# A change to a kernel

A Trainium2 kernel in raw Bass. Each change is traced through the code before it is run; then its result is given, and at the end why.

## The inputs

From the reference program:

~~~python
D_MODEL = 2048
BATCH = 1
SEQ = 256
DEPTH = 1
CHUNK = 64
D_MIX = D_MODEL
N_GROUPS = 4
GROUP_W = D_MIX // N_GROUPS
HEAD_DIM = 64
A_HEADS = GROUP_W // HEAD_DIM
A_HEAD_DIM = HEAD_DIM
A_LORA_W = 64
A_LORA_A = 64
A_LORA_G = 128
A_GN_EPS = A_HEAD_DIM * 1e-5
B_HEADS = GROUP_W // HEAD_DIM
B_HEAD_DIM = HEAD_DIM
IDX_HEADS = 4
IDX_DIM = 64
TOPK_MAX = 256
Q_BLOCK = 128
C_HEADS = GROUP_W // HEAD_DIM
C_HEAD_DIM = HEAD_DIM
LEFT_CHUNKS = 8
REL_CLIP = 256
D_HEADS = GROUP_W // HEAD_DIM
D_KEY_DIM = HEAD_DIM // 2
D_VAL_DIM = HEAD_DIM
RET_GN_EPS = 1e-5
D_FF = 256 * ((8 * D_MODEL // 3 + 255) // 256)
CONV_W = 3
LN_EPS = 1e-5
DEEPNORM_ALPHA = (2 * DEPTH) ** 0.25
DEEPNORM_BETA = (8 * DEPTH) ** -0.25
A_SPLITS = (GROUP_W, GROUP_W, GROUP_W, A_LORA_W, A_LORA_A, A_LORA_G)
B_SPLITS = (GROUP_W, B_HEAD_DIM, B_HEAD_DIM, IDX_HEADS * IDX_DIM, IDX_DIM, IDX_HEADS)
C_SPLITS = (GROUP_W, GROUP_W, GROUP_W)
A_COLS = sum(A_SPLITS)
B_COLS = sum(B_SPLITS)
def setup_inputs(seed: int = 0) -> dict:
    key = jax.random.key(seed)
    ks = iter(jax.random.split(key, 32))
    nrm = lambda shape, scale: jax.random.normal(next(ks), shape, F32) * scale
    L = DEPTH
    return {
        'x': nrm((BATCH, SEQ, D_MODEL), 1.0),
        'c': nrm((BATCH, D_MODEL), 1.0),
        'w_mod': nrm((L, D_MODEL, 6 * D_MODEL), 0.2 * D_MODEL ** -0.5),
        'b_mod': nrm((L, 6 * D_MODEL), 0.01),
        'w_in': nrm((L, D_MODEL, N_IN), D_MODEL ** -0.5),
        'rwkv_mu': jax.random.uniform(next(ks), (L, A_COLS), F32),
        'rwkv_w0': jax.random.uniform(next(ks), (L, GROUP_W), F32, -6.0, 1.0),
        'rwkv_w2': nrm((L, A_LORA_W, GROUP_W), 0.1 * A_LORA_W ** -0.5),
        'rwkv_a0': nrm((L, GROUP_W), 0.1),
        'rwkv_a2': nrm((L, A_LORA_A, GROUP_W), 0.1 * A_LORA_A ** -0.5),
        'rwkv_g2': nrm((L, A_LORA_G, GROUP_W), A_LORA_G ** -0.5),
        'rwkv_kk': 0.85 + nrm((L, GROUP_W), 0.05),
        'rwkv_ka': 1.0 + nrm((L, GROUP_W), 0.05),
        'rwkv_rk': nrm((L, A_HEADS, A_HEAD_DIM), 0.1),
        'rwkv_ln_g': 1.0 + nrm((L, GROUP_W), 0.02),
        'rwkv_ln_b': nrm((L, GROUP_W), 0.02),
        'chunk_rel_bias': nrm((L, C_HEADS, 2 * REL_CLIP + 1), 0.1),
        'w_out': nrm((L, D_MIX, D_MODEL), DEEPNORM_BETA * D_MIX ** -0.5),
        'ln1_g': 1.0 + nrm((L, D_MODEL), 0.02),
        'ln1_b': nrm((L, D_MODEL), 0.02),
        'w_up': nrm((L, D_MODEL, 2 * D_FF), D_MODEL ** -0.5),
        'conv_w': nrm((L, CONV_W, D_FF), CONV_W ** -0.5),
        'conv_b': nrm((L, D_FF), 0.02),
        'w_down': nrm((L, D_FF, D_MODEL), DEEPNORM_BETA * D_FF ** -0.5),
        'ln2_g': 1.0 + nrm((L, D_MODEL), 0.02),
        'ln2_b': nrm((L, D_MODEL), 0.02),
    }
def setup_inputs(seed=0):
    import zlib
    import numpy as np
    out = dict(_drawn_inputs(seed))
    spreads = {}
    factors = {'b_mod': 3.5,
     'rwkv_w2': 8.0,
     'rwkv_a0': 8.0,
     'rwkv_a2': 8.0,
     'rwkv_kk': 8.0,
     'rwkv_ka': 7.767,
     'rwkv_ln_g': 25.128,
     'rwkv_ln_b': 26.469,
     'chunk_rel_bias': 41.836,
     'ln1_g': 2.714,
     'ln1_b': 2.771,
     'conv_b': 8.0,
     'ln2_g': 22.997,
     'ln2_b': 22.07}
    for name, (base, spread) in spreads.items():
        noise = np.random.default_rng([zlib.crc32(name.encode()), seed]).standard_normal(out[name].shape)
        drawn = base * np.exp(spread * noise) if base else spread * noise
        out[name] = jnp.asarray(drawn.astype(out[name].dtype))
    for name, factor in factors.items():
        out[name] = (out[name] * factor).astype(out[name].dtype)
    return out
~~~

## The kernel

This version passes the check below. Parts that the changes do not touch are left out, as marked.

~~~python
import concourse.bass as bass
from concourse import mybir
from contextlib import ExitStack
D, T, P = 2048, 256, 128
KT = D // P
CHUNK, HD = 64, 64
GW = 512
HEADS = GW // HD
D_FF = 256 * ((8 * D // 3 + 255) // 256)
FT = D_FF // P
A_COLS, B_COLS, C_COLS, D_COLS = 3 * GW + 256, GW + 2 * HD + 4 * 64 + 64 + 4, 3 * GW, 2 * 256 + 2 * GW
B0, C0, D0 = A_COLS, A_COLS + B_COLS, A_COLS + B_COLS + C_COLS
# ... lines 13 to 17 left out
TOPK = T // 4
RING = 4
AHEAD = 3
FIRST_RING = 8
N_IN_BLOCKS, N_OUT_BLOCKS, N_UP, N_DOWN_BLOCKS = 12, 4, D_FF // 512, 4
CH_IN = KT // 2
CH_DOWN = FT // 2
ROW1_LAST = RING + 2
N0_OUT = N_IN_BLOCKS * CH_IN - CH_IN // 2
N0_UP = N0_OUT + N_OUT_BLOCKS * CH_IN
N0_DOWN = N0_UP + 2 * N_UP * CH_IN
N_ALL = N0_DOWN + N_DOWN_BLOCKS * CH_DOWN
MOD_W = 1024
MOD_PARTS = 6 * D // MOD_W
MODS_IN = (MOD_PARTS - 2) * KT
MOD_LAPS = 4 * KT // FIRST_RING + (MODS_IN - 4 * KT) // RING
# ... lines 34 to 44 left out
RW = ["turn", "gram"] + [f"{s}{l}" for l in range(1, LEVELS + 1) for s in ("ld", "dx")] + \
# ... lines 46 to 48 left out
UNITS = HEADS // 2
# ... lines 50 to 56 left out
def chunk_at(n):
    g, i = divmod(n, GROUP_CHUNKS)
    if g < GROUPS:
        b = [K_BLOCK, K_BLOCK, LORA, R_BLOCK, R_BLOCK, V_BLOCK, V_BLOCK][i]
        return (b, 4 * g, 4) if b == LORA else (b, 4 * g + 2 * (i in (1, 4, 6)), 2)
    if n < 4 * CH_IN:
        return QI_BLOCK, 4 * (n - GROUPS * GROUP_CHUNKS), 4
    if n < 5 * CH_IN + 4:
        return (4, 2 * (n - 4 * CH_IN), 2) if n < 5 * CH_IN else (5, 4 * (n - 5 * CH_IN), 4)
    b, j = divmod(n + 4, CH_IN)
    return b, 2 * j, 2
DONE_IN = {23: K_BLOCK, 24: LORA, 26: R_BLOCK, 28: V_BLOCK, 32: QI_BLOCK} | \
          {40: 4, 44: 5, 52: 6, 60: 7, 74: 8, 76: 9, 84: 10, 92: 11}
DONE_AT = {b: n for n, b in DONE_IN.items()}
MIXED = {K_BLOCK: 0, LORA: 4, R_BLOCK: 6, V_BLOCK: 10}
EARLY = [10, 14]
ROW1_OUT = RING
SETUP = {(23, 1): "squares", (24, 1): "norms", (26, 0): "lora gates", (25, 0): "inverse", (25, 1): "widen", (26, 1): "spread",
         (29, 1): "lora", (30, 1): "cumulate", (31, 1): "hats", (32, 0): "masks"}
# ... lines 76 to 83 stand in the diff
    return (k // len(RW), RW[k % len(RW)]) if 0 <= k < UNITS * len(RW) else (None, "")
def finish_step(n, half):
    u, stage = rw_stage(n, half)
    if u and stage in FINISH:
        return u - 1, FINISH.index(stage)
    k = 2 * (n - RW_TO) + half
    return (UNITS - 1, k) if 0 <= k < 4 else (None, None)
def mix_step(n, half):
    a = 2 * (n - AT_FROM) + half
    return MIX[a] if 0 <= a < len(MIX) else (None, 0)
def mods_at(n, half):
    if n < RW_FROM:
        return int(n >= FIRST_CHUNKS and half == 1)
# ... lines 97 to 109 stand in the diff
        stage = (k - 2 * RW_FROM) % len(RW)
        free = k < 2 * (RW_FROM - 5) or (3 <= stage <= 12 if k < 2 * RW_TO else k < 2 * AT_FROM + 4)
        if part <= 6 and q >= (part + 1) * KT and free:
            turns[divmod(k, 2)] = part
            part += 1
        q += mods_at(*divmod(k, 2))
    assert part == 7 and q == MODS_IN - KT, (part, q)
    return turns
def step(names, name, u):
    return u * len(names) + names.index(name) + 1
def encoder_layer(nc, x, c, w_mod, b_mod, w_in, rwkv_mu, rwkv_w0, rwkv_w2, rwkv_a0, rwkv_a2, rwkv_g2,
                  rwkv_kk, rwkv_ka, rwkv_rk, rwkv_ln_g, rwkv_ln_b, chunk_rel_bias, w_out, ln1_g, ln1_b,
                  w_up, conv_w, conv_b, w_down, ln2_g, ln2_b, const_f, const_b, out):
    f32, f32r, bf16 = mybir.dt.float32, mybir.dt.float32r, mybir.dt.bfloat16
    ALU, ACT, AX = mybir.AluOpType, mybir.ActivationFunctionType, mybir.AxisListType
# ... lines 125 to 138 left out
    ACC, LATE = sb("ACC", [P, 2, MOD_W], 96), sb("LATE", [P, MOD_W], 139)
# ... lines 140 to 164 left out
    PB, PTB = sb("PB", [P, 2, 384], 147), sb("PTB", [P, 2, 384], 150)
    SC, RL, SEL = sb("SC", [P, 384], 153), sb("RL", [P, 2, T], 154.5), sb("SEL", [P, 384], 156.5, bf16)
    STD, BIA = sb("STD", [P, 2, 384], 157.25), sb("BIA", [P, HEADS, T], 160.25)
# ... lines 168 to 193 left out
    IDENT, ONES, HEADS2, FLIP = cf("ident"), cf("ones"), cf("heads2"), cf("flip")
# ... lines 195 to 205 left out
    with ExitStack() as ctx:
# ... lines 207 to 209 left out
        MM = ctx.enter_context(nc.psum_tensor("M", [P, 4, 512], f32))
        G, M = [GG[:, i, :] for i in range(4)], [MM[:, i, :] for i in range(4)]
        raw_in = [sem(f"raw_in{i}") for i in range(RING)]
        mod_in = [sem(f"mod_in{i}") for i in range(FIRST_RING)]
        hi_done, lo_done = sem("hi_done"), sem("lo_done")
        w_used = sem("w_used")
        evac = [sem("evac_even"), sem("evac_odd")]
        mod_done, mod_sum, mod_col = sem("mod_done"), sem("mod_sum"), sem("mod_col")
# ... lines 218 to 232 left out
        at_s, at_max, at_exp, at_turn, at_pt, at_pv, at_y = (sem("at_" + n) for n in
                                                            ("s", "max", "exp", "turn", "pt", "pv", "y"))
        ret_s, ret_m, ret_pv, ret_y, d_done = (sem("ret_" + n) for n in ("s", "m", "pv", "y", "done"))
        y_pe, y_hi, y_lo = sem("y_pe"), sem("y_hi"), sem("y_lo")
        gb_dve, gb_pe, gb_act = sem("gb_dve"), sem("gb_pe"), sem("gb_act")
# ... lines 238 to 252 left out
        def raw_count(n):
            double = sum(1 for m in range(n % RING, min(n + 1, N0_OUT), RING) if chunk_at(m)[0] == 5)
            return 16 * (n // RING + 1 + double)
        RAW_SHIFT = raw_count(N0_OUT) - 16 * (N0_OUT // RING + 1)
# ... lines 257 to 294 left out
        def _(sp):
# ... lines 296 to 317 left out
            def load_bias():
                sp.wait_ge(a_done, 1)
                sp.dma_start(BIA[:, :, :], bass.AP(tensor=chunk_rel_bias.tensor, offset=129,
                                                   ap=[[1, P], [513, HEADS], [1, T]])).then_inc(bias_in, 16)
            for n in range(N0_OUT):
                b, kt, kts = chunk_at(n)
                if n == 0:
                    sp.wait_ge(mod_done, 10)
                if n >= RING:
                    sp.wait_ge(w_used if n - RING < WHOLE else lo_done, n - RING + 1)
                if n == FIRST_CHUNKS:
                    sp.wait_ge(mod_done, 4 * KT - 4)
# ... lines 330 to 347 left out
                if n == AT_FROM + AHEAD:
                    load_bias()
            with sp.Fori(0, N_OUT_BLOCKS) as b:
                for j in range(CH_IN):
                    sp.wait_ge(lo_done, b * CH_IN + (N0_OUT + j - RING + 1))
                    sp.dma_start(RAW[:, j % RING, :, :], wo[:, 2 * j:2 * j + 2, ds(b * 512, 512)])\
                      .then_inc(raw_in[j % RING], 16)
            with sp.Fori(0, N_UP) as i:
                for j in range(2 * CH_IN):
                    half, jj = divmod(j, CH_IN)
# ... lines 358 to 378 left out
        def _(pool):
# ... lines 380 to 383 left out
            for q in range(4 * KT):
                m, t = divmod(q, KT)
                if q >= FIRST_RING:
                    pool.wait_ge(mod_done, q - FIRST_RING + 1)
# ... lines 388 to 390 left out
            def parts(first, last, turn):
                with pool.Fori(first, last) as m:
                    for t in range(KT):
                        pool.wait_ge(mod_done, m * KT + (turn * KT + t - RING + 1))
# ... lines 395 to 398 left out
            def last_of_in(ts):
                for t in ts:
                    pool.wait_ge(mod_done, 9 * KT + t - RING + 1)
                    pool.dma_start(MODR[:, t % RING, :], wm[:, t, 9 * MOD_W:10 * MOD_W]).then_inc(mod_in[t % RING], 16)
            b_row = lambda at: b_mod[0:1, at * P:at * P + D].rearrange("a (s n) -> a s n", s=2)
            pool.wait_ge(at_y, 2)
# ... lines 405 to 410 left out
            def last_parts(i, ks):
                for k in ks:
                    pool.wait_ge(mod_done, i * 8 + (MODS_IN + k - RING + 1))
# ... lines 414 to 431 left out
            pool.wait_ge(gb_act, 8)
# ... lines 433 to 437 left out
        def _(act):
            def split_hi(n):
                if n < WHOLE or n >= N_ALL:
                    return
                s = n % RING
                act.wait_ge(raw_in[s], raw_count(n))
                if RING <= n < N_ALL - ROW1_LAST + RING:
                    act.wait_ge(w_used, n - RING + 1)
                if n < N0_OUT and chunk_at(n)[0] == 5:
                    act.activation(narrow(WHI, s), narrow(RAW, s), ACT.Copy).then_inc(hi_done, 1)
                else:
                    act.activation(split_weights(n)[0], RAW[:, s, :, :], ACT.Copy).then_inc(hi_done, 1)
# ... lines 450 to 462 left out
            for n in range(AHEAD):
                split_hi(n)
            for kt in range(KT):
                if kt and kt % 4 == 0:
                    for n in range((kt // 4 - 1) * GROUP_CHUNKS, kt // 4 * GROUP_CHUNKS):
                        split_hi(n + AHEAD)
                act.wait_ge(h_new, kt + 1)
                act.activation(HHI[:, kt, :], XT[:, kt, :], ACT.Copy).then_inc(h_hi, 1)
            def evac_in(b):
# ... lines 472 to 486 left out
                elif b == 5:
                    act.activation(DUP[0:64, :, :], IDENT[0:64, 0:64].unsqueeze(1).broadcast_to((64, 2, 64)), ACT.Copy)
# ... lines 489 to 544 left out
            def rwkv(u, stage):
                def pe():
                    act.wait_ge(rw_pe, step(RW, stage, u))
                if stage == "turn":
                    pe()
                    odd = IDENT[:, 1:P:2].rearrange("p (b t) -> p t b", t=2).unsqueeze(2).broadcast_to((P, 2, 4, 32))
# ... lines 551 to 586 left out
                    act.activation(SA[:, :], M[0][:, 0:128], ACT.Copy).then_inc(rw_act, 1)
                elif stage == "y1":
                    pe()
                    act.activation(YA[:, 1, u * P:u * P + 64], M[2][:, 0:64], ACT.Copy)
                    act.activation(YA[:, 1, u * P + 64:(u + 1) * P], M[3][:, 0:64], ACT.Copy).then_inc(rw_act, 1)
            def head_norm(part, y, squares, s, count):
                if part == 0:
                    act.wait_ge(centred, count)
                    act.activation(squares, y, ACT.Square).then_inc(squared, 1)
                else:
                    act.wait_ge(var_sum, count)
                    act.activation(RS[:, s], S2[:, s], ACT.Sqrt).then_inc(std_done, 1)
            def indexer(i):
                act.wait_ge(ix_pe, i + 1)
                if i >= 2:
# ... lines 602 to 610 stand in the diff
                    for t, (a, b) in enumerate([(0, 128), (128, 384)]):
                        k = g * 16 + t * 8 + h
# ... lines 613 to 624 stand in the diff
                    for t in range(2):
                        act.activation(YD[:, t, :], M[2 + t][:, :], ACT.Copy).then_inc(ret_y, 1)
            def norm_d(part, late=False):
                if part == 0 or late:
                    head_norm(part, YD[:, :, :], YSQ[:, :, :], slice(0, 16), UNITS + 1)
            def y_bank(k):
                return G[k % 2] if k < BESIDE else M[k % 2]
            def y_tiles(k):
                act.wait_ge(y_pe, k + 1)
                r = ORDER[k]
                act.activation(HHI[:, 2 * r:2 * r + 2, :], y_bank(k)[:, :], ACT.Copy).then_inc(y_hi, 1)
            due = None, None
            for n in range(FIRST_CHUNKS, N0_OUT):
                for half in range(2):
                    u, f = due
                    if f in (0, 1):
                        head_norm(f, YA[:, :, u * P:(u + 1) * P], YSU[:, :, :], slice(4 * u, 4 * u + 4), u + 1)
                    if half == 1:
                        split_hi(n + AHEAD)
                    u, stage = rw_stage(n, half)
                    kind, a = mix_step(n, half)
                    if (n, half) in SETUP:
                        setup(SETUP[n, half])
                    elif stage:
                        rwkv(u, stage)
                    elif kind == "indexer":
# ... lines 651 to 661 stand in the diff
                    due = finish_step(n, half)
                if n == DONE_AT[5]:
                    act.wait_ge(vw_pe, 1)
                    act.activation(BK[:, :, :], G[3][:, :], ACT.Copy).then_inc(evac[1], 1)
                    turned = G[2][:, :].rearrange("p (w t n) -> p w t n", w=2, t=2)
                    act.activation(BVW[:, :, 0:64], turned[:, 0, :, 64:128], ACT.Copy)
                    act.activation(BVW[:, :, 64:68], turned[:, 1, :, 64:68], ACT.Copy).then_inc(evac[1], 1)
                if n == DONE_AT[10] - 1:
# ... lines 670 to 675 stand in the diff
            for n in range(N0_OUT + 2, N0_OUT + 6):
                split_hi(n + AHEAD)
            y_tiles(6)
            y_tiles(7)
            for i, nb in enumerate((2, 3, 0, 1)):
                act.wait_ge(gb_pe, i + 1)
                act.activation(GB1[:, nb * 512:(nb + 1) * 512], M[nb][:, :], ACT.Identity, bias=ONES[:, 0:1]).then_inc(gb_act, 1)
            for n in range(N0_OUT + 6, N0_UP - AHEAD):
                split_hi(n + AHEAD)
            for t in range(2):
                act.wait_ge(ln_var, t + 1)
                act.activation(MV[:, 4 * t + 2:4 * t + 3], MV[:, 4 * t + 1:4 * t + 2], ACT.Sqrt,
                               bias=EPS[:, 0:1]).then_inc(ln_std, 1)
                if t == 0:
                    for n in range(N0_UP, N0_UP + AHEAD):
                        split_hi(n)
# ... lines 692 to 696 left out
            for r in range(1, 8, 2):
# ... lines 698 to 713 left out
                if kt in EARLY:
                    split_hi(N0_UP + AHEAD + EARLY.index(kt))
# ... lines 716 to 718 left out
            def up_block(i, early=0):
                for j in range(2 * CH_IN):
                    if j >= early:
                        split_hi_at((j + AHEAD) % RING, i * (2 * CH_IN // RING) + (N0_UP + j + AHEAD) // RING,
                                    i * (2 * CH_IN) + (N0_UP + j + AHEAD))
# ... lines 724 to 748 left out
            for n in range(N0_DOWN, N_ALL):
                split_hi(n + AHEAD)
# ... lines 751 to 753 left out
                if n == N0_DOWN + 2:
                    act.wait_ge(w_used, N0_DOWN)
                    for nb in range(4):
                        act.activation(GB2[:, nb * 512:(nb + 1) * 512], G[nb][:, :], ACT.Identity, bias=ONES[:, 0:1]).then_inc(gb_act, 1)
# ... lines 758 to 762 left out
        def _(dve):
# ... lines 764 to 769 left out
            def split_lo(n):
# ... lines 771 to 774 left out
                if n < N0_OUT and chunk_at(n)[0] == 5:
# ... lines 776 to 784 left out
            def mod_add(m, t):
                q = m * KT + t
                s, w, landed = mod_slot(q)
                dve.wait_ge(mod_in[s], landed)
                a, ck = ACC[:, m % 2, :] if m < 9 else LATE[:, :], CC[:, t:t + 1]
                if t == 0:
                    if 2 <= m < 9:
                        dve.wait_ge(mod_sum, m - 1)
                    ins = dve.tensor_scalar(a, w, ck, None, ALU.mult)
                else:
                    dve.wait_ge(mod_done, q)
                    ins = dve.scalar_tensor_tensor(a, w, ck, a, ALU.mult, ALU.add)
                ins.then_inc(mod_done, 1)
            def mod_cols(m):
                dve.wait_ge(mod_sum, m + 1)
                if m < GROUPS:
                    two = lambda a: a[:, 0:32].rearrange("p (s k) -> p s k", s=2)[:, :, 4 * m:4 * m + 4]
                    dve.tensor_tensor(two(MC), M[3][:, 0:8].rearrange("p (s k) -> p s k", s=2), two(BMC), ALU.add)\
                       .then_inc(mod_col, 1)
                    return
                at = slice(8 * m + 16, 8 * m + 24)
                dve.tensor_tensor(MC[:, at], M[3][:, 0:8], BMC[:, at], ALU.add)\
                   .then_inc(mod_col, 1)
# ... lines 808 to 812 left out
            for t in range(KT):
                mod_add(0, t)
# ... lines 815 to 827 left out
            for g in range(GROUPS):
                mod_add(g + 1, 0)
                mod_cols(g)
# ... lines 831 to 833 left out
                mod_add(g + 1, 1)
                for kt in range(4 * g, 4 * g + 4):
                    h_split(kt, 0)
                if g == 0:
                    for n in range(AHEAD):
                        split_lo(n)
                if g < GROUPS - 1:
                    for t in range(MODS_BESIDE_H, KT):
                        mod_add(g + 1, t)
                        if t % 2:
                            split_lo(g * GROUP_CHUNKS + t // 2 - 1 + AHEAD)
# ... lines 845 to 904 left out
            def rwkv(u, stage):
# ... lines 906 to 915 left out
                if stage == "gram":
# ... lines 917 to 921 left out
                    eye = IDENT[:, 0:P:2].rearrange("p (b t) -> p t b", t=2).unsqueeze(2).broadcast_to((P, 2, 4, 32))
# ... lines 923 to 939 left out
                elif stage.startswith("dx"):
# ... lines 941 to 1013 left out
            def indexer(i):
# ... lines 1015 to 1019 left out
                t, h = divmod(i, 4)
                a, w = 128 * t, P * (t + 1)
                sc = SC[:, a:a + w]
                dve.wait_ge(ix_act, i + 1)
                if h:
                    dve.wait_ge(ix_dve, i)
                dve.scalar_tensor_tensor(sc, RL[:, i % 2, 0:w], W4[:, i:i + 1],
                                         sc if h else CBT[:, CB["band"] + a:CB["band"] + a + w],
                                         ALU.mult, ALU.add).then_inc(ix_dve, 1)
            def best_keys(rnd):
                t, r = divmod(rnd, TOPK // 8)
                sc = SC[:, 128 * t:128 * t + P * (t + 1)]
                if r == 0:
                    dve.wait_ge(ix_dve, 4 * t + 4)
                mark(dve.max(T8, sc))
                settle()
                mark(dve.match_replace(sc, T8, sc, TAKEN))
                settle()
# ... lines 1038 to 1055 stand in the diff
                    settle()
                    o = M[3][:, :].rearrange("p (h t n) -> p h t n", h=4, t=2)
                    for t in range(2):
                        ins = dve.tensor_tensor(
                            YG[2 - g][:, t, h0 * HD:(h0 + 4) * HD].rearrange("p (h n) -> p h n", n=HD),
                            o[:, :, t, :], bc(REC[:, 8 * t + h0:8 * t + h0 + 4], (P, 4, HD)), ALU.mult)
                    ins.then_inc(at_y, 1)
            def retention(a):
                for h in range(2 * a, min(2 * a + 2, HEADS)):
                    dve.wait_ge(ret_s, h + 1)
                    if h >= 2:
                        dve.wait_ge(ret_pv, h - 1)
                    dve.tensor_tensor(STD[:, h % 2, :], M[h % 2][:, 0:384], cb("ret", 384), ALU.mult)\
                       .then_inc(ret_m, 1)
            def norm_d(part):
# ... lines 1071 to 1084 left out
            for n in range(FIRST_CHUNKS, N0_OUT):
                for half in range(2):
                    for _ in range(mods_at(n, half)):
                        mod_add(*divmod(q, KT))
                        q += 1
                    ld = rw_stage(n, half)[1].startswith("ld")
                    if half == 1 and not ld:
                        split_lo(n + AHEAD)
                    if last_turn is not None:
                        mod_cols(last_turn)
                    last_turn = turns.get((n, half))
                    u, stage = rw_stage(n, half)
                    kind, a = mix_step(n, half)
                    if (n, half) in SETUP:
                        setup(SETUP[n, half])
                    elif stage:
                        rwkv(u, stage)
                    elif kind == "indexer":
# ... lines 1103 to 1109 stand in the diff
                        norm_d(a)
                    if half == 1 and ld:
                        split_lo(n + AHEAD)
# ... lines 1113 to 1121 stand in the diff
                if n == AT_FROM - 1:
                    gate_a()
                if n + 1 < N0_OUT and n + 1 in DONE_IN:
                    evac_in(DONE_IN[n + 1])
            split_lo(N0_OUT + AHEAD)
            norm_d(1)
            split_lo(N0_OUT + 1 + AHEAD)
            norm_d(2)
            evac_in(N_IN_BLOCKS - 1)
            split_lo(N0_OUT + 2 + AHEAD)
            settle()
            dve.wait_ge(evac[1], EV[11])
            dve.tensor_tensor(YD[:, :, :], YD[:, :, :], DG[:, :, :], ALU.mult).then_inc(d_done, 1)
            dve.wait_ge(brow_in, 16)
            dve.wait_ge(mod_done, MODS_IN - KT)
# ... lines 1137 to 1139 left out
            split_lo(N0_OUT + 3 + AHEAD)
            y_tiles(6)
            y_tiles(7)
            def layer_stats(t):
                dve.bn_aggr(MV[:, 4 * t:4 * t + 2], BST[:, 24 * t:24 * t + 24]).then_inc(ln_var, 1)
            def normalise(t, cols):
                return dve.tensor_scalar(X1[:, t, cols], X1[:, t, cols], MV[:, 4 * t:4 * t + 1],
                                         MV[:, 4 * t + 3:4 * t + 4], ALU.subtract, ALU.mult)
            def row_std(t):
                dve.wait_ge(ln_std, t + 1)
                mean, rstd = MV[:, 4 * t:4 * t + 1], MV[:, 4 * t + 3:4 * t + 4]
                mark(dve.reciprocal(rstd, MV[:, 4 * t + 2:4 * t + 3]))
                settle()
                dve.scalar_tensor_tensor(NMR[:, t:t + 1], mean, -1.0, rstd, ALU.mult, ALU.mult).then_inc(ln_shift, 1)
                if t == 1:
                    normalise(1, slice(0, D // 2)).then_inc(zn_done, 1)
            for b in range(N_OUT_BLOCKS):
# ... lines 1157 to 1169 stand in the diff
                    settle()
                    mark(dve.tensor_tensor(SHB, SHB, MC[:, SH2:SH2 + KT], ALU.add))
                at = slice(b * 512, (b + 1) * 512)
                for t in range(2):
                    if last and t == 0:
                        dve.wait_ge(row0_done, 1)
                    else:
                        dve.wait_ge(w_used, N0_OUT + (b + 1) * CH_IN)
                    mark(dve.tensor_tensor(ZT1[:, :], G[2 * (b % 2) + t][:, :], GB1[:, at], ALU.mult))
                    settle()
                    mark(dve.scalar_tensor_tensor(X1[:, t, at], XR[:, t, at], ALPHA, ZT1[:, :], ALU.mult, ALU.add))
                    settle()
                    dve.bn_stats(BST[:, t * 24 + b * 6:t * 24 + b * 6 + 6], X1[:, t, at]).then_inc(evac[b % 2], 1)
                    if last:
                        dve.wait_ge(evac[0], EV1[0])
# ... lines 1185 to 1227 left out
            def up_block(i, mods, early=0):
                own[0], own[1] = n_own, i * OWN_UP
                for j in range(2 * CH_IN):
                    if j >= early:
                        split_lo_at((j + AHEAD) % RING, i * (2 * CH_IN) + (N0_UP + j + AHEAD))
# ... lines 1233 to 1236 left out
                    if mods and j % 2:
# ... lines 1238 to 1240 left out
                        dve.wait_ge(mod_done, i * 8 + (MODS_IN + k - 9))
                        a = ACC2[k % 2][:, :]
                        dve.scalar_tensor_tensor(a, MODR2[:, k % RING, :], CC4[:, k // 2:k // 2 + 1], a,
                                                 ALU.mult, ALU.add).then_inc(mod_done, 1)
                    if j == 0:
                        if mods:
                            dve.wait_ge(mod_done, i * 8 + (MODS_IN - 8))
# ... lines 1248 to 1301 left out
            for b in range(N_DOWN_BLOCKS):
                for j in range(CH_DOWN):
                    n = N0_DOWN + b * CH_DOWN + j
                    split_lo(n + AHEAD)
# ... lines 1306 to 1313 left out
                if b == 0:
                    dve.wait_ge(gb_act, 8)
# ... lines 1316 to 1348 left out
        def _(pe):
# ... lines 1350 to 1369 left out
            def mod_reduce(acc):
                for q in range(8):
                    ins = mm(M[3][:, q:q + 1], acc[:, q * P:(q + 1) * P], ONES[:, 0:1],
                             start=True, stop=True)
                ins.then_inc(mod_sum, 1)
            pe.wait_ge(cf_in, 16)
            pe.wait_ge(prow_in, 16 * 13)
            for g, n in enumerate((122, 120, 96)):
                pe.transpose(M[g][:, 0:n], PROW[0:n, g, :], IDENT[0:n, 0:n]).then_inc(pcol_pe, 1)
            pe.wait_ge(x_in, 32)
            for r in range(8):
                if r >= 4:
                    pe.wait_ge(xt_act, r - 3)
                for q in range(4):
                    kt, t = 2 * r + q // 2, q % 2
                    ins = pe.transpose(G[r % 4][:, q * P:(q + 1) * P], X0[:, t, kt * P:(kt + 1) * P], IDENT)
                ins.then_inc(xt_pe, 1)
            def first_parts(ms):
                for m in ms:
                    pe.wait_ge(mod_done, (m + 1) * KT)
                    if m:
                        pe.wait_ge(mod_col, m)
                    mod_reduce(ACC[:, m % 2, :])
# ... lines 1393 to 1432 left out
            def setup(what):
# ... lines 1434 to 1464 left out
                elif what == "spread":
                    pe.wait_ge(kn_wide, 1)
                    for i in range(2):
                        for q in range(2):
                            for t in range(2):
                                c = t * 8 + 2 * (2 * i + q)
                                ins = mm(M[3 - i][:, q * T + t * P:q * T + (t + 1) * P],
                                         KWIDE[:, c:c + 2, :].rearrange("p h n -> p (h n)"), IDENT,
                                         start=True, stop=True)
                        ins.then_inc(kn_pe, 1)
            def rwkv(u, stage):
# ... lines 1476 to 1482 left out
                if stage == "turn":
# ... lines 1484 to 1488 left out
                    for q, src in enumerate((BH, KH)):
                        for i in range(2):
                            pe.transpose(M[2][:, (2 * q + i) * P:(2 * q + i + 1) * P], src[:, i * P:(i + 1) * P], IDENT)
                    for i in range(2):
                        pe.transpose(M[3][:, i * P:(i + 1) * P], PA[:, 8 + u, i * P:(i + 1) * P], IDENT)
# ... lines 1494 to 1506 left out
                elif stage.startswith("ld"):
# ... lines 1508 to 1517 left out
                    for q in pieces:
                        a = inv if l == LEVELS else block_half(inv, 1)
                        ins = pe.transpose(turned_bank(l)[:, q * P:(q + 1) * P], a[:, q * P:(q + 1) * P], IDENT)
                    ins.then_inc(rw_flip, 1)
                    return
                elif stage.startswith("dx"):
# ... lines 1524 to 1574 left out
                        mm(M[2 + h][:, 0:64], ET[:, prob(h, 1), :], SA[:, hc])
                        ins = mm(M[2 + h][:, 0:64], FTR[:, prob(h, 1), :],
                                 VTA[:, 1, u * P + h * 64:u * P + h * 64 + 64], stop=True)
                ins.then_inc(rw_pe, 1)
            def gate_a():
                pe.wait_ge(rw_act, UNITS * len(RW_ACT))
                pe.wait_ge(lnab_in, 48)
                for t in range(2):
                    mm(M[t][:, :], PA[:, 13, t * P:(t + 1) * P], G2[:, :], start=True, stop=True).then_inc(a_gate, 1)
            def indexer(i):
                t, h = divmod(i, 4)
                if i == 0:
                    pe.wait_ge(a_done, 1)
                if i >= 2:
                    pe.wait_ge(ix_act, i - 1)
# ... lines 1590 to 1599 stand in the diff
                        pe.wait_ge(ix_act, 8)
                        pe.wait_ge(late_in, 16)
                        pe.wait_ge(bias_in, 16)
                    if g == 1 and h == 0:
                        pe.wait_ge(sel_done, 2)
                    for j in range(2):
                        o = M[j]
                        if g == 1:
                            mm(o[:, 0:384], IDB, SEL[:, :], start=True)
                            mm(o[:, 0:384], cb("slope", i=h + j), cb("dist", 384))
                        else:
                            mm(o[:, 0:384], IDB, cb("band", 384), start=True)
                            mm(o[:, 0:128], BIA[:, h + j, 0:128], FLIP)
                            mm(o[:, 128:256], BIA[:, h + j, 128:256], FLIP)
                            mm(o[:, 256:384], BIA[:, h + j, 0:128], FLIP)
                    kk = 0 if g == 1 else h // 2
                    for j in range(2):
                        mm(M[j][:, 0:128], q_[rows[j], h // 2, 0:128], k_[rows[j], kk, 0:128])
# ... lines 1618 to 1634 stand in the diff
                    vals = [BVW[:, t, 0:64] for t in range(2)] if g == 1 else \
                        [CV[:, t, hh * HD:(hh + 1) * HD] for t in range(2)]
                    o = M[3][:, (hh % 4) * P:(hh % 4 + 1) * P]
                    mm(o[:, 0:64], PTB[:, i % 2, 0:128], vals[0], start=True, stop=True)
                    mm(o[:, 64:128], PTB[:, i % 2, 128:256], vals[0], start=True)
                    mm(o[:, 64:128], PTB[:, i % 2, 256:384], vals[1], stop=True).then_inc(at_pv, 1)
            def retention(a):
                if a == 0:
                    pe.wait_ge(at_exp, 16)
                    pe.wait_ge(at_pt, 16)
                    pe.wait_ge(at_y, 4)
                    pe.wait_ge(evac[0], EV[10])
                    pe.wait_ge(evac[1], EV[9])
                for h in range(2 * a, min(2 * a + 2, HEADS)):
                        if h >= 2:
# ... lines 1650 to 1655 left out
                for hh in range(max(2 * a - 2, 0), 2 * a):
                        pe.wait_ge(ret_m, hh + 1)
                        hc, st = slice(hh * HD, (hh + 1) * HD), STD[:, hh % 2, :]
# ... lines 1659 to 1665 left out
            def y_tiles(k):
# ... lines 1667 to 1672 left out
                if r in (2, 3, 4):
                    pe.wait_ge(at_y, {4: 2, 2: 3, 3: 4}[r])
                for q in range(4):
                    kt, t = 2 * r + q // 2, q % 2
                    y = YG[kt // 4][:, t, (kt % 4) * P:(kt % 4 + 1) * P]
                    ins = pe.transpose(y_bank(k)[:, q * P:(q + 1) * P], y, IDENT)
                ins.then_inc(y_pe, 1)
            turns = mod_turns()
            for n in range(N0_OUT):
                if n <= FIRST_CHUNKS and n % GROUP_CHUNKS == 0:
                    first_parts((n // GROUP_CHUNKS,))
                for half in range(2):
                    w_in_half(n, half)
                    if (n, half) == (DONE_AT[5], 0):
# ... lines 1687 to 1690 left out
                        for t in range(2):
                            at = slice(t * P, (t + 1) * P)
                            pe.transpose(G[2][:, at], KV[:, at], IDENT)
                            ins = pe.transpose(G[2][:, T + t * P:T + t * P + 68], KIW[0:68, at], IDENT[0:68, 0:68])
                        ins.then_inc(vw_pe, 1)
                    if (n, half) in turns:
                        m = turns[n, half]
                        if n >= RW_TO:
                            pe.wait_ge(rw_act, UNITS * len(RW_ACT))
                        pe.wait_ge(mod_done, (m + 1) * KT)
                        pe.wait_ge(mod_col, m)
                        mod_reduce(ACC[:, m % 2, :])
                    u, stage = rw_stage(n, half)
                    kind, a = mix_step(n, half)
                    if (n, half) in SETUP:
                        setup(SETUP[n, half])
                    elif stage:
                        rwkv(u, stage)
                    elif kind == "indexer":
# ... lines 1710 to 1716 stand in the diff
                        norm_d(a)
                    if (n, half) in TURNED:
                        y_tiles(ORDER.index(TURNED[n, half]))
                if n == RW_TO:
                    gate_a()
            def gate_rows(banks, acc, nbs=range(4)):
                for nb in nbs:
                    mm(banks[nb][:, :], ONES, acc[nb // 2][:, nb % 2 * 512:nb % 2 * 512 + 512], start=True, stop=True)\
                        .then_inc(gb_pe, 1)
            def w_out_chunks(b, js):
                for j in js:
                    if j == 0:
                        pe.wait_ge(evac[b % 2], EV0[b % 2] + 2 * (b // 2))
                    pe.wait_ge(lo_done, N0_OUT + b * CH_IN + j + 1)
                    for kk in range(2):
                        kt = 2 * j + kk
                        ins = tm(j % RING, kk, kt, out_pair(b), kt == 0, kt == KT - 1)
                    ins.then_inc(w_used, 1)
            pe.wait_ge(y_lo, BESIDE)
            w_out_chunks(0, range(6))
            pe.wait_ge(d_done, 1)
            y_tiles(6)
            y_tiles(7)
            pe.wait_ge(gb_dve, 1)
            gate_rows(M, [ACC[:, 1, :], ACC[:, 0, :]], (2, 3))
            pe.wait_ge(y_lo, 8)
# ... lines 1743 to 1756 stand in the diff
                    for kk in range(2):
                        kt = 2 * j + kk
                        ins = tm(j % RING, kk, kt, out_pair(N_OUT_BLOCKS - 1), False, kt == KT - 1, ts=[t])
                    if t == 1:
                        ins.then_inc(w_used, 1)
                if t == 0:
                    ins.then_inc(row0_done, 1)
            pe.wait_ge(gb_act, 4)
            def x_tiles(r, ts=range(2)):
                if ts[-1] == 0:
                    pe.wait_ge(zn_act, 1)
                else:
                    pe.wait_ge(*((zn_done, 1) if r < 4 else (zn_act, 3)))
                if r >= 4:
                    pe.wait_ge(*((h_odd, r // 2 - 1) if r % 2 else (h_new, KT + r // 2 - 1)))
                for kt in (2 * r, 2 * r + 1):
                    for t in ts:
                        q = kt % 2 * 2 + t
                        ins = pe.transpose(M[r % 4][:, q * P:(q + 1) * P], X1[:, t, kt * P:(kt + 1) * P], IDENT)
# ... lines 1776 to 1810 left out
            pe.wait_ge(mod_done, MOD_PARTS * KT)
# ... lines 1812 to 1824 left out
            for b in range(N_DOWN_BLOCKS):
                i, bb = divmod(b, 2)
# ... lines 1827 to 1839 left out
def _constants():
# ... lines 1841 to 1865 left out
    for h in range(HEADS):
# ... lines 1867 to 1872 left out
def kernel(**inputs):
# ... lines 1874 to 1880 left out
    for name, a in [(n, inputs[n]) for n in _INS] + [("const_f", const_f), ("const_b", const_b)]:
        a = _np.ascontiguousarray(a)
        arrays[f"in_{name}_dram"] = a
        args.append(nc.dram_tensor(f"in_{name}_dram", a.shape, _mybir.dt.from_np(a.dtype), kind="ExternalInput").ap())
    args.append(nc.dram_tensor("out_0_dram", (1, T, D), _mybir.dt.float32, kind="ExternalOutput").ap())
# ... lines 1886 to 1888 left out
~~~

## The check

Each version is built for the chip and then run in the instruction-level simulator with its race detector on. The run must end, and the outputs must be finite and agree with the reference within bounds. A version can fail by a data race, a semaphore race, a deadlock, NaN or inf, wrong values, a read of memory that it has not written, or a refusal by the build. The simulator fills memory that was never written with NaN and refuses most reads of bytes that still belong to an earlier tile.

## Change 1, to the kernel above

~~~diff
--- before.py
+++ after.py
@@ -76,8 +76,9 @@
 RW_FROM = 33
 RW_TO = RW_FROM + UNITS * len(RW) // 2
 AT_FROM = RW_TO + 2
-MIX = [("indexer", i) for i in range(4)] + [("attention", i) for i in range(2 * (HEADS + 2))] + \
-      [("retention", i) for i in range(5)] + [("norm", 0)]
+MIX = [("indexer", i) for i in range(4)] + [("attention", 0), ("", 0)] + \
+      [("attention", i) for i in range(1, 2 * HEADS + 2)] + [("retention", i) for i in range(5)] + [("norm", 0)]
+RANKS = {("indexer", 2): (0, 1), ("indexer", 3): (2, 3)} | {("attention", i): (2 * i + 4, 2 * i + 5) for i in range(6)}
 FINISH = ["sa0", "state", "rhs1", "y1"]
 def rw_stage(n, half):
     k = 2 * (n - RW_FROM) + half
@@ -97,13 +98,14 @@
     if n < RW_TO:
         u, stage = rw_stage(n, half)
         spare = u == 0 and stage in FINISH or u == UNITS - 1 and stage in ("rhs0", "sa1")
-        return int(stage in ("turn", "ld3", "ld4") or stage.startswith("dx") or spare)
+        return int(stage in ("turn", "ld3", "ld4", "ld5") or stage.startswith("dx") or spare)
     if AT_FROM + 2 <= n < AT_FROM + 6:
         return 0
-    return (2 if (n, half) in ((AT_FROM + 1, 0), (AT_FROM + 1, 1)) else 1) if AT_FROM <= n < AT_FROM + 15 else 0
+    return int(AT_FROM <= n < AT_FROM + 15 and n != AT_FROM + 1)
 TURNED = {(85, 0): 0, (86, 0): 1, (89, 0): 4, (89, 1): 2, (90, 0): 5, (90, 1): 3}
 ORDER = list(TURNED.values()) + [6, 7]
 BESIDE = len(TURNED)
+LATE_SUMS = [5, 6, 7, 10, 11, 12, 13, 14, 15, 18, 19, 20, 21, 22, 23, 24]
 def mod_turns():
     turns, part, q = {}, 4, 4 * KT + MODS_BESIDE_H
     for k in range(2 * N_IN_BLOCKS * CH_IN):
@@ -602,9 +604,9 @@
                     act.wait_ge(ix_dve, i - 1)
                 w = P * (i // 4 + 1)
                 act.activation(RL[:, i % 2, 0:w], M[i % 2][:, 0:w], ACT.Relu).then_inc(ix_act, 1)
-            def attention(g, h):
-                if h < HEADS:
-                    i = g * HEADS + h
+            def attention(i):
+                g, h = divmod(i, HEADS)
+                if g < 2:
                     act.wait_ge(at_max, i + 1)
                     if i >= 2:
                         act.wait_ge(at_turn, i - 1)
@@ -613,12 +615,11 @@
                         ins = act.activation(PB[:, i % 2, a:b], M[i % 2][:, a:b], ACT.Exp,
                                              bias=NM[:, 2 * h + t:2 * h + t + 1], accum_out=SUM[:, k:k + 1])
                     ins.then_inc(at_exp, 1)
-                if 1 <= h <= HEADS:
-                    i = g * HEADS + h - 1
-                    act.wait_ge(at_turn, i + 1)
-                    if i >= 2:
-                        act.wait_ge(at_pv, i - 1)
-                    act.activation(PTB[:, i % 2, :], M[2][:, 0:384], ACT.Copy).then_inc(at_pt, 1)
+                if 1 <= i <= 2 * HEADS:
+                    act.wait_ge(at_turn, i)
+                    if i >= 3:
+                        act.wait_ge(at_pv, i - 2)
+                    act.activation(PTB[:, (i - 1) % 2, :], M[2][:, 0:384], ACT.Copy).then_inc(at_pt, 1)
             def retention(a):
                 if a == 4:
                     act.wait_ge(ret_pv, HEADS)
@@ -651,11 +652,10 @@
                         indexer(2 * a)
                         indexer(2 * a + 1)
                     elif kind == "attention":
-                        attention(*divmod(a, HEADS + 2))
+                        attention(a)
                     elif kind == "retention":
                         retention(a)
                     elif kind == "norm":
-                        split_hi(N0_OUT + AHEAD)
                         norm_d(a)
                     if (n, half) in TURNED:
                         y_tiles(ORDER.index(TURNED[n, half]))
@@ -670,6 +670,7 @@
                     act.wait_ge(a_done, 1)
                 if n + 1 < N0_OUT and n + 1 in DONE_IN:
                     evac_in(DONE_IN[n + 1])
+            split_hi(N0_OUT + AHEAD)
             norm_d(1, late=True)
             split_hi(N0_OUT + 1 + AHEAD)
             evac_in(N_IN_BLOCKS - 1)
@@ -1038,18 +1039,19 @@
                 if r == TOPK // 8 - 1:
                     dve.tensor_scalar(SEL[:, 128 * t:128 * t + P * (t + 1)], sc, TAKEN, -BIG,
                                       ALU.not_equal, ALU.mult).then_inc(sel_done, 1)
-            def attention(g, h):
-                if h < HEADS and h % 2 == 0:
-                    dve.wait_ge(at_s, g * HEADS + h + 2)
+            def attention(i):
+                g, h = divmod(i, HEADS)
+                if g < 2 and h % 2 == 0:
+                    dve.wait_ge(at_s, i + 2)
                     for t, (a, b) in enumerate([(0, 128), (128, 384)]):
                         ins = dve.tensor_reduce(NM[:, 2 * h + t:2 * h + t + 3:2], MM[:, 0:2, a:b], AX.X, ALU.max,
                                                 negate=True)
                     ins.then_inc(at_max, 2)
-                if h in (5, 9):
-                    h0 = h - 5
-                    dve.wait_ge(at_pv, g * HEADS + h0 + 4)
-                    if g or h0:
-                        dve.wait_ge(at_y, 2 * g + h0 // 4)
+                if i >= 5 and i % 4 == 1:
+                    g, h0 = divmod(i - 5, HEADS)
+                    dve.wait_ge(at_pv, i - 1)
+                    if i > 5:
+                        dve.wait_ge(at_y, (i - 5) // 4)
                     rec, sums = (a.rearrange("p (t h) -> p t h", t=2)[:, :, h0:h0 + 4]
                                  for a in (REC, SUM[:, 16 * g:16 * g + 16]))
                     mark(dve.reciprocal(rec, sums))
@@ -1103,7 +1105,7 @@
                         indexer(2 * a)
                         indexer(2 * a + 1)
                     elif kind == "attention":
-                        attention(*divmod(a, HEADS + 2))
+                        attention(a)
                     elif kind == "retention":
                         retention(a)
                     elif kind == "norm":
@@ -1113,9 +1115,8 @@
                     u, f = finish_step(n, half)
                     if u is not None:
                         finish(u, f)
-                    if kind == "attention" and a < TOPK // 8:
-                        best_keys(2 * a)
-                        best_keys(2 * a + 1)
+                    for rnd in RANKS.get((kind, a), ()):
+                        best_keys(rnd)
                     if turned is not None:
                         y_tiles(ORDER.index(turned))
                     turned = TURNED.get((n, half))
@@ -1157,13 +1158,12 @@
                 last = b == N_OUT_BLOCKS - 1
                 for j in range(4 * (b == 0), CH_IN - AHEAD * last):
                     split_lo(N0_OUT + b * CH_IN + j + AHEAD)
-                    if 0 <= b * CH_IN + j - 5 < KT:
-                        mod_add(9, b * CH_IN + j - 5)
-                    if b == 2 and j == 6:
-                        mod_cols(7)
+                    if b * CH_IN + j in LATE_SUMS:
+                        mod_add(9, LATE_SUMS.index(b * CH_IN + j))
                 dve.wait_ge(gb_act, 4)
                 dve.wait_ge(lnp_in, 32)
                 if last:
+                    mod_cols(7)
                     dve.wait_ge(mod_col, 8)
                     mark(dve.tensor_tensor(SCG, PCOL[:, PR["ln1_g"]:PR["ln1_g"] + KT], MC[:, SC2:SC2 + KT], ALU.mult))
                     mark(dve.tensor_tensor(SHB, PCOL[:, PR["ln1_b"]:PR["ln1_b"] + KT], MC[:, SC2:SC2 + KT], ALU.mult))
@@ -1590,10 +1590,10 @@
                 w = P * (t + 1)
                 mm(M[h % 2][:, 0:w], BQI[rows[h % 2], h // 2, t * P:(t + 1) * P], BK[rows[h % 2], 1, 0:w],
                    start=True, stop=True).then_inc(ix_pe, 1)
-            def attention(g, h):
+            def attention(i):
+                g, h = divmod(i, HEADS)
                 q_, k_ = (CQ, CK) if g == 0 else (BQ, BK)
-                if h < HEADS and h % 2 == 0:
-                    i = g * HEADS + h
+                if g < 2 and h % 2 == 0:
                     if i:
                         pe.wait_ge(at_exp, i)
                     else:
@@ -1618,17 +1618,16 @@
                     for j in range(2):
                         mm(M[j][:, 128:384], q_[rows[j], h // 2, 128:256], k_[rows[j], kk, 0:256], stop=True)\
                             .then_inc(at_s, 1)
-                if 1 <= h <= HEADS:
-                    i = g * HEADS + h - 1
-                    pe.wait_ge(at_exp, i + 1)
-                    if i >= 1:
-                        pe.wait_ge(at_pt, i)
+                if 1 <= i <= 2 * HEADS:
+                    pe.wait_ge(at_exp, i)
+                    if i >= 2:
+                        pe.wait_ge(at_pt, i - 1)
                     for b in range(3):
-                        ins = pe.transpose(M[2][:, b * P:(b + 1) * P], PB[:, i % 2, b * P:(b + 1) * P], IDENT)
+                        ins = pe.transpose(M[2][:, b * P:(b + 1) * P], PB[:, (i - 1) % 2, b * P:(b + 1) * P], IDENT)
                     ins.then_inc(at_turn, 1)
-                if h >= 2:
-                    hh = h - 2
-                    i = g * HEADS + hh
+                if i >= 2:
+                    i = i - 2
+                    g, hh = divmod(i, HEADS)
                     pe.wait_ge(at_pt, i + 1)
                     if hh % 4 == 0:
                         pe.wait_ge(at_y, i // 4) if i else pe.wait_ge(mod_col, 7)
@@ -1710,7 +1709,7 @@
                         indexer(2 * a)
                         indexer(2 * a + 1)
                     elif kind == "attention":
-                        attention(*divmod(a, HEADS + 2))
+                        attention(a)
                     elif kind == "retention":
                         retention(a)
                     elif kind == "norm":
@@ -1743,14 +1742,10 @@
             gate_rows(M, [ACC[:, 1, :], ACC[:, 0, :]], (0, 1))
             w_out_chunks(0, (6, 7))
             for b in range(1, N_OUT_BLOCKS):
-                if b == 2:
-                    w_out_chunks(b, range(5))
-                    pe.wait_ge(mod_done, MODS_IN)
-                    pe.wait_ge(gb_act, 4)
-                    mod_reduce(LATE[:, :])
-                    w_out_chunks(b, range(5, CH_IN))
-                    continue
                 w_out_chunks(b, range(CH_IN - ROW1_OUT * (b == N_OUT_BLOCKS - 1)))
+            pe.wait_ge(mod_done, MODS_IN)
+            pe.wait_ge(gb_act, 4)
+            mod_reduce(LATE[:, :])
             for t in range(2):
                 for j in range(CH_IN - ROW1_OUT, CH_IN):
                     pe.wait_ge(lo_done, N0_UP - CH_IN + j + 1)
~~~

### Trace

1. The hunks in order.
- Tables: `MIX` is rebuilt and `RANKS` is new. `mods_at` gains `ld5`, loses the mods at n = AT_FROM+1, and `LATE_SUMS` is new.
- ACT: `attention(i)` runs over one index (PB, PTB, SUM, M[0..2]). `split_hi(N0_OUT + AHEAD)` moves behind the loop.
- DVE: `attention(i)` (NM, REC, YG, M[0], M[1], M[3]); `best_keys` is called through `RANKS`; `mod_add(9, ..)` follows `LATE_SUMS`; `mod_cols(7)` moves to the last w_out block.
- PE: `attention(i)` (M[0..3]). The reduction of LATE into M[3] moves behind four chunks of block 3.

2. Slots. N0_OUT = 12*8-4 = 92. The old `MIX` had 4+20+5+1 = 30 halves. `AT_FROM <= n < AT_FROM + 15` and a last mod slot at 91 suggest AT_FROM = 77. The new list has 4+1+1+17+5+1 = 29 entries.
- Indexers: (77,0) to (78,1).
- Attention 0: (79,0); the empty entry: (79,1).
- Attention 1..17: (80,0) to (88,0).
- Retention: (88,1) to (90,1); norm: (91,0).

The kind `""` matches no branch and no `RANKS` key.

3. Ranking. Does any round read SC early or repeat?
- Keys: indexer 2 gives 0,1; indexer 3 gives 2,3; attention 0..5 give 4..15. That is sixteen rounds, each once.
- Round 0 waits `ix_dve` 4, met by indexer calls 0..3 at (77,0) and (77,1). It works on SC[0:128], while calls 4..7 write SC[128:384], so the two are disjoint.
- Round 8 follows attention 2 and waits `ix_dve` 8.
- `sel_done` reaches 1 after round 7 and 2 after round 15, at attention 5. PE asks for 2 at attention 8. DVE's attention 5 needs only `at_pv` 4, from PE's step 5, so no cycle forms.

4. Attention on PE and ACT, first trips.
- i=0: scores 0 and 1 go to M[0], M[1]; ACT does exp 0.
- i=1: PE waits `at_exp` 1, transposes PB[0] into M[2], `at_turn` 1. ACT does exp 1, then waits `at_turn` 1 and copies to PTB[0], `at_pt` 1.
- i=2: PE waits `at_exp` 2 and writes scores 2 and 3. It waits `at_pt` 1 before M[2] is rewritten, transposes PB[1], then does PV 0 with PTB[0]. ACT's exp 2 rewrites PB[0] after `at_turn` 1.
- i=3: the copy to PTB[0] waits `at_pv` 1, which is PV 0.

Each reuse is covered.

5. The seam, i=8. Can group 1 touch what group 0 still uses? PE waits `at_exp` 8 and `sel_done` 2 and writes scores 8 and 9. It transposes PB[1] (problem 7) after `at_exp` 8 and `at_pt` 7, then does PV 6, where `i = i - 2` and `divmod` give g=0, hh=6, so values come from CV. The score code used g=1 before that rebinding. NM[0..3] is rewritten after `at_s` 10, which PE raises only after `at_exp` 8, so the old biases have been used. SUM columns differ by 16g. The seam closes.

6. Outputs and the end. DVE acts at i = 5, 9, 13, 17 with `at_pv` 4, 8, 12, 16, and PE's step i raises exactly i-1. PE's first PV of each set (problems 4, 8, 12) waits `at_y` 1, 2, 3. Reciprocals wait `at_y` 1, 2, 3 before REC is rewritten. At i=16, g=2 gives no scores, only transpose 15 and PV 14; i=17 does PV 15. Final counts are `at_exp` 16, `at_pt` 16, `at_y` 4, which is what retention asks. The transposes r=4,2,3 wait for 2,3,4, in slots from (89,0) on, which come later.

7. Mod count. Does the assertion in `mod_turns` still hold? Old tail: 2 at n=77, 4 at 78, 18 at 83..91, so 24. New tail: 2+0+18 = 20. `ld5` adds one per unit, UNITS = 4, so +4, if LEVELS is at least 5. LEVELS is left out; a 128-row inverse by doubling needs 6 or 7. The sum is unchanged and q ends at 144.

8. Reduction slots move earlier. With LEVELS = 6 and 78 mods at RW_FROM (an inference, since the constants are left out), part 5 moves from `ld4` to `dx3` of unit 1 and part 6 to `dx1` of unit 3. Is M[3] free there? The `free` test permits stages 3 to 12, and both lie inside. PE waits `mod_done` for the whole part and `mod_col` m; DVE reads the columns in the next half. ACC reuse holds: `mod_add(7,0)` waits `mod_sum` 6 and `mod_add(8,0)` waits 7. The banks that `dx1` uses are not all printed, so some risk stays.

9. Norm at (91,0). PE, DVE and ACT all reach it one half after retention 4. No earlier operation of any of the three depends on chunk 91's second half. ACT's order of high splits stays 94 then 95, so `hi_done` still counts in chunk order. `norm_d(1, late=True)` follows.

10. Late sums. Visited indices are b=0: 4..7, b=1: 8..15, b=2: 16..23, b=3: 24..28. All sixteen entries are visited, ascending: three, six, six and one. At the end of b=0 three are done, as before, so the `lnp_in` wait meets the same pool state. The last add, at index 24, brings `mod_done` to 160.

11. Can DVE and PE block each other in block 3? PE's chunks 0..3 need `lo_done` N0_OUT+28, reached by the split at j=0 (N0_OUT+27). The split at j=4, N0_OUT+31, reuses chunk N0_OUT+27's slot, which PE finishes before the reduction. Then PE needs `mod_done` 160 and `gb_act` 4, both available. DVE's `mod_cols(7)` waits `mod_sum` 8, which PE gives before its row loop. PE's `row0_done` chunks need `lo_done` up to N0_UP, already issued. No cycle.

12. M[3] after that. The gate rows were read by ACT (`gb_act` 4) before the reduction writes. DVE waits `mod_col` 8 before SCG and SHB, hence before the statistics that lead to `zn_act`. `x_tiles` waits `zn_act` or `zn_done`, so it cannot overwrite M[3][:, 0:8] early. The Trainium skill requires guarding PSUM by bank and quadrant; these chains do. LATE lives from byte 139K to 143K; its later tenants are not printed.

13. Pool's `at_y` 2 wait is now met at (84,0) instead of (83,1). By then group 0's reads of C data are finished. Loads for part 8 presumably precede it, since the rows belong to the tail; the lines are left out.

14. Forecast: no printed line fails. The riskiest access is the LATE reduction into M[3] in block 3, closed by `gb_act` 4 before and `mod_col` 8 after. What remains is M[3] at the shifted mod turns and address sharing in unprinted lines.

Verdict before the run: it passes the check (chance of passing: 80 in 100).

### Result

The version passed the check.

## Why change 1 passed

A near version failed with a data race:

~~~text
RaceCondition: Single-core race (core 0)
WRITE(WHI_50) without proper synchronization with prior op READ(WHI_50) which is DVE instruction #543, but this WRITE is only synchronized with DVE instructions through #540.
Prior Instruction I-3839 : DVE TensorTensor wait:S[hi_done]>=95 out=[dt.float32r@WLO_51_set+2048:[[4096, 128], [1, 1024]]] in=[dt.float32@RAW_49_set+2048:[[4096, 128], [1, 1024]], dt.float32@WHI_50_set+2048:[[4096, 128], [1, 1024]]] op=AluOpType.subtract  update:S[lo_done]++1
[cut]
~~~

From that version to this one:

~~~diff
--- before.py
+++ after.py
@@ -657,5 +657,4 @@
                         retention(a)
                     elif kind == "norm":
-                        split_hi(N0_OUT + AHEAD)
                         norm_d(a)
                     if (n, half) in TURNED:
@@ -672,4 +671,5 @@
                 if n + 1 < N0_OUT and n + 1 in DONE_IN:
                     evac_in(DONE_IN[n + 1])
+            split_hi(N0_OUT + AHEAD)
             norm_d(1, late=True)
             split_hi(N0_OUT + 1 + AHEAD)
~~~

The list before the change had 30 entries and put norm in half 1 of n=91, after `if half == 1: split_hi(n + AHEAD)` had split chunk 94. The new list has 29 entries, and norm falls on (91,0), before that split. The near version kept `split_hi(N0_OUT + AHEAD)` in the norm branch, so ACT split chunk 95 before chunk 94.

Every split raises the same `hi_done`, and DVE's low split of chunk 94 waits `hi_done` 95. With the order swapped, chunk 95's increment meets that wait. DVE then subtracts with WHI slot 94 % 4 = 2 before ACT has written chunk 94 there.

The message shows that DVE instruction: `wait:S[hi_done]>=95`, reading WHI at +2048, which is slot 2 at 1024 elements a slot. The writing instruction is cut; it is likely ACT's high split of chunk 94. That split waits for raw data and for chunk 90's use, neither of which orders it behind this read.

In the passing version `split_hi(N0_OUT + AHEAD)` stands after the loop, so the order is 94, then 95. DVE also does `split_lo(N0_OUT + AHEAD)` after its loop. The deciding rule comes from the code: a bare count names chunk n only if increments arrive in chunk order. The message confirms the broken case.

On a chip. No chip run of this version is shown, and a pass in the simulator leaves that open.

The trace in hindsight. The forecast was right. Step 9 decided it: norm moves to (91,0), yet the high splits stay 94 then 95, so `hi_done` still counts in chunk order. The near run tests exactly that. The last step named the LATE reduction into M[3] as riskiest; the one fault a run showed lay in step 9's place. Step 7 rested on the left-out LEVELS, step 8 on inferred constants and partly unprinted banks, step 12 on unprinted tenants of LATE, and step 13 presumed the order of Pool's loads. The pass settles these doubts for the checker only.

To carry over. When a schedule list gets shorter or longer, find the half into which each entry moves, and check that work placed in its branch still raises a counting semaphore in the order in which the waiting engine numbers the chunks.
